# A change to a kernel

A Trainium2 kernel in Tile. Each change is traced through the code before it is run; then its result is given, and at the end why.

## The inputs

From the reference program:

~~~python
D_MODEL = 1024
BATCH = 1
SEQ = 512
DEPTH = 1
CTX_LEN = 256
GRID_W = 64
EPS = 1e-6
HG_HEADS = 4
HG_DK = 128
HG_DV = 128
HG_KDIM = HG_HEADS * HG_DK
HG_WIDTH = HG_HEADS * HG_DV
CHUNK = 32
HY_WIDTH = 512
HY_SHORT = 3
HY_EMB = 33
HY_FILTER_HIDDEN = 64
HY_FILTER_SCALE = 0.05
HY_DECAY_TARGET = 1e-2
HY_FAST_PCT = 0.3
HY_SLOW_PCT = 1.5
SPLIT_POINTS = (HG_KDIM, 2 * HG_KDIM, 3 * HG_KDIM, 3 * HG_KDIM + HG_WIDTH,
                3 * HG_KDIM + 2 * HG_WIDTH, 3 * HG_KDIM + 2 * HG_WIDTH + 3 * HY_WIDTH)
IN_WIDTH = 3 * HG_KDIM + 2 * HG_WIDTH + 3 * HY_WIDTH + 2 * D_MODEL
N_GROUPS = 4
EXPERTS_PER_GROUP = 8
TOP_K = 2
D_EXPERT = 512
kernel_name = "hybrid_hgrn2_hyena_hmoe_dit_block"
F32 = jnp.float32
~~~

The reference program's inputs, by name, type and shape:

~~~text
x: float32 [1, 512, 1024]
c: float32 [1, 1024]
ctx: float32 [1, 256, 1024]
c_ctx: float32 [1024]
ada_w: float32 [1, 1024, 6144]
ada_b: float32 [1, 6144]
norm1_g: float32 [1, 1024]
norm2_g: float32 [1, 1024]
w_in: float32 [1, 1024, 6144]
hgrn_lb: float32 [2, 2, 512]
hgrn_norm_g: float32 [1, 128]
hy_conv_w: float32 [1, 3, 1536]
hy_conv_b: float32 [1, 1536]
hy_filt_w1: float32 [1, 33, 64]
hy_filt_b1: float32 [1, 64]
hy_filt_freq1: float32 [1, 64]
hy_filt_w2: float32 [1, 64, 64]
hy_filt_b2: float32 [1, 64]
hy_filt_freq2: float32 [1, 64]
hy_filt_w3: float32 [1, 64, 1024]
hy_d: float32 [1, 512]
w_proj_a: float32 [1, 512, 1024]
w_proj_b: float32 [1, 512, 1024]
w_out: float32 [1, 1024, 1024]
moe_router_g_w: float32 [1, 1024, 4]
moe_router_g_b: float32 [1, 4]
moe_router_e_w: float32 [1, 4, 1024, 8]
moe_router_e_b: float32 [1, 4, 8]
moe_w_gate: float32 [1, 4, 8, 1024, 512]
moe_w_up: float32 [1, 4, 8, 1024, 512]
moe_w_down: float32 [1, 4, 8, 512, 1024]
final_norm_g: float32 [1024]
~~~

## The kernel

This version passes the check below. Parts that the changes do not touch are left out, as marked.

~~~python
import math
from contextlib import ExitStack
import concourse.bass as bass
import concourse.tile as tile
from concourse import mybir
from concourse.bass import ds
from concourse._compat import with_exitstack
F32 = mybir.dt.float32
F32R = mybir.dt.float32r
BF = mybir.dt.bfloat16
I32 = mybir.dt.int32
AF = mybir.ActivationFunctionType
OP = mybir.AluOpType
AX = mybir.AxisListType
P = 128
T = 512
NT = 4
TC = 256
D = 1024
KD = 8
H = 4
EPS = 1e-6
NE = 32
CAP = 64
NEXTRA = 15
NA = 19
NB = 23
NJ = 14
NU = 3
N8 = 10
FIX = 4
W1 = 8
# ... lines 33 to 35 left out
ORD = (5, 3, 2, 7, 6, 0, 4, 1)
LEAD = 2
BIG = 16
LAG = 4
ADA = 2
NV = 5
NW = 12
LK = (4, 2)
PN = ()
K0 = 12
K1 = 0
PLAN = (26, 28, 36, 38, 44, 54, 57, 62, 76, 80, 84, 94, 112)
TWO_PI_HI = 6.28125
TWO_PI_LO = 2.0 * math.pi - 6.28125
MAGIC = 12582912.0
C_ID, C_MF, C_MD, C_ONE, C_TRI, C_TOK, C_WT, C_I32, C_HALF, C_N = 0, 128, 256, 288, 416, 544, 548, 580, 612, 614
@with_exitstack
def kernel_body(ctx: ExitStack, tc: tile.TileContext, a, out, dbg=None):
    nc = tc.nc
    V, G = nc.vector, nc.gpsimd
    dbg = dbg or {}
    PSUM = bass.MemoryType.PSUM
    NOSYNC = mybir.DependencyInfo(mybir.DependencyClass.NoSync, mybir.DependencyReason.DATA)
    def dump(name, tile_ap, idx=None):
        if name in dbg:
            dst = dbg[name] if idx is None else dbg[name][idx]
            nc.sync.dma_start(dst, tile_ap)
    const = ctx.enter_context(tc.tile_pool(name="const", bufs=1))
    dram = ctx.enter_context(tc.tile_pool(name="dram", bufs=1, space=bass.MemoryType.DRAM))
    pp = ctx.enter_context(tc.tile_pool(name="pp", bufs=1, space=PSUM))
    base = ctx.enter_context(tc.tile_pool(name="base", bufs=1))
    mid = ctx.enter_context(tc.tile_pool(name="mid", bufs=1))
    front = ExitStack()
    fp = front.enter_context(tc.tile_pool(name="front", bufs=1))
    def ps_mm(shape=(P, 512)):
        return pp.tile(list(shape), F32, name="ps_mm", tag="mm", bufs=4)
    def ps_t(shape=(P, 512)):
        return pp.tile(list(shape), F32, name="ps_t", tag="t", bufs=4)
    def th(name, shape=(P, 512), dt=F32):
        return fp.tile(list(shape), dt, name=name, tag="h", bufs=NB)
    def tj(name, shape=(P, 512), dt=F32):
        return fp.tile(list(shape), dt, name=name, tag="j", bufs=NJ)
    def ts(name, shape=(P, 512), dt=F32):
        return fp.tile(list(shape), dt, name=name, tag="s", bufs=3)
    def ta(name, shape=(P, 2, 512), dt=F32):
        return mid.tile(list(shape), dt, name=name, tag="a", bufs=NA)
    def unit(name, shape, dt=F32):
        return base.tile(list(shape), dt, name=name, tag="w8", bufs=NU)
    gate, users = [None], []
    def act(o, i, f, **kw):
        r = nc.scalar.activation(o, i, f, **kw)
        if f not in (AF.Copy, AF.Identity, AF.Square):
            users.append(r)
            if gate[0] is not None:
                tc.add_manual_dep(r.ins, gate[0].ins.name, NOSYNC, reason="activation table")
        return r
    def act_set(name):
        p = nc.scalar.preload_act_table_set(name)
        for r in users:
            tc.add_manual_dep(p.ins, r.ins.name, NOSYNC, reason="activation table")
        users.clear()
        gate[0] = p
    EXPLN, SIGM, SILU = "natural_log_exp_and_others", "sigmoid_and_others", "silu_and_others"
    def mm(o, l, r, start=True, stop=True):
        nc.tensor.matmul(o, l, r, start=start, stop=stop)
    def mm3(o, l, r, start, stop):
        mm(o, l[1], r[0], start, False)
        mm(o, l[0], r[1], False, False)
        mm(o, l[0], r[0], False, stop)
    def split(view, shape):
        hi = fp.tile(list(shape), F32R, name="wh", tag="wh", bufs=2)
        lo = fp.tile(list(shape), F32R, name="wl", tag="wl", bufs=2)
        act(hi, view, AF.Copy)
        V.tensor_sub(lo, view, hi)
        return hi, lo
    def later(r):
        return tc.keep_in_program_order(r)
    cst = const.tile([P, C_N], F32, name="cst")
# ... lines 114 to 118 left out
    cT = const.tile([P, 2, KD], F32, name="cT")
# ... lines 120 to 128 left out
    eps_t = const.tile([P, 1], F32, name="eps_t")
# ... lines 130 to 146 left out
    zero = const.tile([P, 512], BF, name="zero")
    V.memset(zero, 0.0)
    def warm(n):
        p = ps_t()
        for i in range(n):
            mm(p, zero[:, 0:P], zero)
    V.tensor_copy(fw[0:33, 0, 64:P], fw[0:33, 0, 0:64])
    V.tensor_copy(fw[0:64, 1, 64:P], fw[0:64, 1, 0:64])
    pf = const.tile([P, 4], F32, name="pf")
    prm = const.tile([P, P], F32, name="prm", tag="prm")
    def cw(w, n):
        return prm[:, w * 12 + n:w * 12 + n + 1]
    def cb(n):
        return prm[:, 36 + n:37 + n]
    def hyd(n):
        return prm[:, 48 + n:49 + n]
    ng = prm[:, 68:69]
    xs_d = dram.tile([T, D], F32, name="xs_d")
    mrow_d = dram.tile([4, D], F32, name="mrow_d")
    ada_v = a["ada_w"][0].rearrange("(p k) n -> p k n", k=KD)
    w_in_v = a["w_in"][0].rearrange("(k p) n -> p k n", p=P)
    def columns2(c0, c1):
        w = unit("wi", (P, 2, KD, P))
        nc.sync.dma_start(w[:, 0], w_in_v[:, :, c0:c0 + P])
        nc.sync.dma_start(w[:, 1], w_in_v[:, :, c1:c1 + P])
        return w[:, 0], w[:, 1]
    def columns(c0):
        w = unit("wi", (P, KD, 256))
        nc.sync.dma_start(w, w_in_v[:, :, c0:c0 + 256])
        return w[:, :, 0:P], w[:, :, P:2 * P]
# ... lines 177 to 188 left out
    for k in range(KD):
        if k == NU:
            for m in range(4):
                nc.sync.dma_start(tabf[m], a["k_tabf"][:, m])
        aws.append(unit("aw", (P, 2048)))
        nc.sync.dma_start(aws[k], ada_v[:, k, 0:2048])
    firsts = columns2(2560, 3072)
    pada = ps_mm()
    def ada_row(k):
        for j in range(4):
            mm(pada[32 * j:32 * j + 32], ccs[:, k, :], aws[k][:, j * 512:(j + 1) * 512], k == 0, k == KD - 1)
    order = ExitStack()
    order.enter_context(tc.manual_schedule(engines={mybir.EngineType.PE, mybir.EngineType.DVE}))
    warm(W1)
    pz = ps_t()
    mm(pz, fw[0:33, 0], zT[0:33])
# ... lines 205 to 208 left out
    ccs = const.tile([P, KD, 32], F32, name="ccs")
    V.memset(ccs, 0.0)
    act_set(SILU)
    for j in range(2):
        act(ccs[:, :, j], cT[:, j, :], AF.Silu)
    def sin_layer(ps, b, f, nm):
        x = tj(nm + "a")
        V.tensor_scalar(x, ps, pf[:, b:b + 1], pf[:, f:f + 1], op0=OP.add, op1=OP.mult)
        n = tj(nm + "n")
        V.tensor_scalar(n, x, 1.0 / (2.0 * math.pi), MAGIC, op0=OP.mult, op1=OP.add)
        V.tensor_scalar(n, n, MAGIC, None, op0=OP.subtract)
        V.scalar_tensor_tensor(x, n, -TWO_PI_HI, x, op0=OP.mult, op1=OP.add)
        V.scalar_tensor_tensor(x, n, -TWO_PI_LO, x, op0=OP.mult, op1=OP.add)
        V.tensor_scalar(x, x, 3.1415925, -3.1415925, op0=OP.min, op1=OP.max)
        s = tj(nm + "s")
        act(s, x, AF.Sin)
        return s
# ... lines 226 to 233 left out
    h2f = sin_layer(pz, 2, 3, "f2")
    warm(W3)
    act_set(EXPLN)
    def rstd_of(x, nm, junk, n=D):
        ss = const.tile([P, 1], F32, name=nm + "s", tag="st", bufs=8)
        act(junk, x, AF.Square, accum_out=ss)
        act(ss, ss, AF.Ln, scale=1.0 / n, bias=eps_t)
        r = const.tile([P, 1], F32, name=nm + "r", tag="st", bufs=8)
        act(r, ss, AF.Exp, scale=-0.5)
        return r
    hp, hm, xn = [], [], []
    def filters(m):
        for j, (dst, nm) in enumerate(((hp, "hp"), (hm, "hm"))):
            ph = ps_t()
            mm(ph, h2f[:, m * P:(m + 1) * P], w3[:, j])
            x = tj(f"{nm}{m}")
            V.tensor_mul(x, ph, dec[m])
            dst.append(x)
    def normed(i):
        r = rstd_of(xts[i], "x", th("junk", (P, D), BF))
        xn.append(ta("xn", (P, D)))
        V.tensor_scalar(xn[i], xts[i], r, None, op0=OP.mult)
    def dft_steps(b, srcs_c, srcs_s, new, r, hold=False):
        for cs, src in ((0, srcs_c), (2, srcs_s)):
            p2 = []
            for par in range(2):
                p = ps_mm() if hold and cs and not par else ps_t()
                for aa in range(2):
                    mm(p, tabf[cs + par][:, aa, b * P:(b + 1) * P], src[par * 2 + aa], aa == 0, aa == 1)
                p2.append(p)
                if par == 0:
# ... lines 265 to 277 left out
    def dft(b, srcs_c, srcs_s, new):
        r = []
        for _ in dft_steps(b, srcs_c, srcs_s, new, r):
            pass
        return r
    def new_a():
        t = ta("spec")
        return t[:, 0], t[:, 1]
# ... lines 286 to 313 left out
    VLO = (0, 2, 4, 6)
    def turned(k, pool):
        p = pool()
        for i in range(NT):
            nc.tensor.transpose(p[:, i * P:(i + 1) * P], xn[i][:, k * P:(k + 1) * P], ident)
        return p
# ... lines 320 to 328 left out
    gc = const.tile([P, 2, KD], F32, name="gc", tag="gc")
    sc = const.tile([P, 2, KD], F32, name="sc")
    def by_k(x):
        return x.rearrange("p (j k) -> p k j", k=4)
    def shift_scale(j):
        V.tensor_add(by_k(sc[:, j]), pc[:, :, 0, :, j], by_k(prm[:, 81:89]))
        V.tensor_add(by_k(gc[:, j]), pc[:, :, 1, :, j], by_k(prm[:, 89:97]))
        V.scalar_tensor_tensor(gc[:, j], gc[:, j], 1.0, prm[:, 73:81], op0=OP.add, op1=OP.mult)
# ... lines 337 to 340 left out
    ws = [[fp.tile([P, KD, P], F32R, name=n, tag=n, bufs=2) for n in ("wh", "wl")] for w in firsts]
    pair = [ps_mm() for w in ws]
    def high(j):
        act(ws[j][0], firsts[j], AF.Copy)
    def low(j, eng):
        eng.tensor_sub(ws[j][1], firsts[j], ws[j][0])
    def partial(j, k):
        hi, lo = ws[j]
        mm3(pair[j], (hi[:, k], lo[:, k]), (hT[k][:, 0], hT[k][:, 1]), k == 0, k == KD - 1)
    raw = []
    def ready(k):
        if k + 5 < KD:
            pre.append(turned(k + 5, (ps_t, ps_mm, ps_t)[k]))
        raw.append(ts("hraw"))
        g, s = gc[:, 0, k:k + 1], sc[:, 0, k:k + 1]
        V.tensor_scalar(raw[k], pre[k], g, s, op0=OP.mult, op1=OP.add)
        hT.append(ta("hT", dt=F32R))
        act(hT[k][:, 0], pre[k], AF.Identity, scale=g, bias=s)
    def rest(k):
        (V if k in VLO else G).tensor_sub(hT[k][:, 1], raw[k], hT[k][:, 0])
# ... lines 361 to 380 left out
    def parts_of(w):
        return split(w, (P, KD, P))
    def times_x(w):
        p = ps_mm()
        for k in range(KD):
            mm3(p, (w[0][:, k], w[1][:, k]), (hT[k][:, 0], hT[k][:, 1]), k == 0, k == KD - 1)
        return p
    def times_ctx(w):
        q = ps_mm((P, TC))
        for k in range(KD):
            mm3(q, (w[0][:, k], w[1][:, k]), (hcT[k // 2][:, k % 2, 0], hcT[k // 2][:, k % 2, 1]), k == 0, k == KD - 1)
        return q
    def proj(w):
        return times_x(parts_of(w))
    def conv3(u, p, n):
        act(u, p, AF.Identity, scale=cw(1, n), bias=cb(n))
        V.scalar_tensor_tensor(u[:, 1:T], p[:, 0:T - 1], cw(0, n), u[:, 1:T], op0=OP.mult, op1=OP.add)
        V.scalar_tensor_tensor(u[:, 0:T - 1], p[:, 1:T], cw(2, n), u[:, 0:T - 1], op0=OP.mult, op1=OP.add)
# ... lines 399 to 423 left out
    def weights():
        for j in range(1, 4):
            yield from columns2(2560 + P * j, 3072 + P * j)
        for j in range(0, 4, 2):
            yield from columns(3584 + P * j)
        for h in range(4):
            yield from columns2(512 + P * h, 1024 + P * h)
            yield from columns2(1536 + P * h, P * h)
        for c in range(2):
            yield from columns(2048 + 256 * c)
# ... lines 434 to 438 left out
    def evac(n, p):
        if n < 8:
            j = n // 2
            if n % 2 == 0:
                conv3(u[j], p, j)
            else:
                x1 = tj("x1")
                conv3(x1, p, 4 + j)
                G.tensor_mul(u[j], u[j], x1)
        else:
            conv3(x0[n - 8], p, n)
    wsrc = weights()
    seq = [parts_of(next(wsrc))]
    evac(0, pair[0])
    ncx = norm_ctx()
    last = pair[1]
    def advance(n):
        nonlocal last
        p = times_x(seq.pop(0))
        seq.append(parts_of(next(wsrc)))
        evac(n - 1, last)
        last = p
# ... lines 461 to 465 left out
    last = times_x(seq.pop(0))
    seq.append(parts_of(next(wsrc)))
    ut = []
    for m in range(4):
# ... lines 470 to 479 left out
    Y = []
# ... lines 481 to 503 left out
    def new_j():
        return tj("dx"), tj("dy")
    seq.append(parts_of(next(wsrc)))
    r0 = dft(0, ut, ut, new_j)
    y0 = product(0, r0)
    evac(8, last)
    next(y0)
    last = times_x(seq.pop(0))
    seq.append(parts_of(next(wsrc)))
    next(y0)
    r1 = dft(1, ut, ut, new_j)
# ... lines 515 to 517 left out
    last = times_x(seq.pop(0))
    seq.append(parts_of(next(wsrc)))
    next(y1)
    evac(10, last)
    last = times_x(seq.pop(0))
    seq.append(parts_of(next(wsrc)))
    next(y1)
    next(y1)
    evac(11, last)
    Z, ZC, VB, VC, Q, S = {}, {}, {}, {}, {}, {}
    def gate_of(h, d, w):
        p, q = times_x(w), times_ctx(w)
        if d == 0:
            ZC[h] = tj("zc", (P, 2, TC))
        Z[d, h] = tj("z")
        act(Z[d, h], p, AF.Copy)
        V.tensor_copy(ZC[h][:, d], q)
    gate_of(0, 0, seq.pop(0))
    yb = []
    for j in range(4):
# ... lines 538 to 553 left out
        yb.append((hl[:, 0], hl[:, 1]))
    seq.append(parts_of(next(wsrc)))
    gate_of(0, 1, seq.pop(0))
    order.close()
    order.enter_context(tc.manual_schedule(engines={mybir.EngineType.PE}))
    seq.append(parts_of(next(wsrc)))
    lbc = const.tile([P, 3, 8], F32, name="lbc")
    mx = const.tile([P, 8], F32, name="lbm")
    V.tensor_max(mx, prm[:, 52:60], prm[:, 60:68])
    e01 = const.tile([P, 2, 8], F32, name="lbe")
# ... lines 564 to 570 left out
    def lb(d, h):
        return lbc[:, 0, d * 4 + h:d * 4 + h + 1]
    def oml(d, h):
        return lbc[:, 1, d * 4 + h:d * 4 + h + 1]
    smask = fp.tile([P, T + 32], F32, name="smask")
# ... lines 576 to 578 left out
    def steps_x(w, p):
        for k in range(KD):
            mm3(p, (w[0][:, k], w[1][:, k]), (hT[k][:, 0], hT[k][:, 1]), k == 0, k == KD - 1)
            yield 2
    def steps_ctx(w, q):
        for k in range(KD):
            mm3(q, (w[0][:, k], w[1][:, k]), (hcT[k // 2][:, k % 2, 0], hcT[k // 2][:, k % 2, 1]), k == 0, k == KD - 1)
            yield 1
    def following():
        seq.extend(parts_of(w) for w in [next(wsrc, None)] if w is not None)
    def value_query(h):
        w, p, q = seq.pop(0), ps_mm(), ps_mm((P, TC))
# ... lines 591 to 616 left out
    def gate_steps(h, d):
        w, p, q = seq.pop(0), ps_mm(), ps_mm((P, TC))
        yield from steps_x(w, p)
        Z[d, h] = tj("z")
        act(Z[d, h], p, AF.Copy)
        yield from steps_ctx(w, q)
        following()
        if d == 0:
            ZC[h] = tj("zc", (P, 2, TC))
        V.tensor_copy(ZC[h][:, d], q)
    gr = []
    def readout_gates():
        for n in range(4):
            w, p = seq.pop(0), ps_mm()
            yield from steps_x(w, p)
            following()
            x = tj("g")
            act(x, p, AF.Copy)
            gr.append(x)
    def sig_head(h):
        act_set(SIGM)
        sgc = th("sgc", (P, 2, TC))
        act(sgc, ZC[h], AF.Sigmoid)
        act(ZC[h], ZC[h], AF.Sigmoid, scale=-1.0)
        sg = []
        for d in range(2):
            sg.append(th("sg"))
            act(sg[d], Z[d, h], AF.Sigmoid)
            act(Z[d, h], Z[d, h], AF.Sigmoid, scale=-1.0)
        act_set(EXPLN)
        for d in range(2):
            act(sgc[:, d], sgc[:, d], AF.Ln, scale=oml(d, h), bias=lb(d, h))
            act(sg[d], sg[d], AF.Ln, scale=oml(d, h), bias=lb(d, h))
        return sgc, sg
    at = fp.tile([P, 4, P], F32, name="at", tag="at")
    atd = fp.tile([P, 4, 32], F32, name="atd")
# ... lines 653 to 681 left out
    def r4(x):
        return x.rearrange("p (b l c) -> p b l c", l=4, c=32)
    def r16(x):
        return x.rearrange("p (j c) -> p j c", c=32)
    def gla(d, h, lf):
# ... lines 687 to 699 left out
        E = const.tile([P, 4, 4], F32, name="E", tag="E", bufs=2)
# ... lines 701 to 711 left out
        F = const.tile([P, 4, 16], F32, name="F", tag="F", bufs=2)
# ... lines 713 to 732 left out
        KU = th("KU")
# ... lines 734 to 825 left out
    def readout(h):
        ot, sq = late.pop(0)
        act(sq, sq, AF.Ln, bias=eps_t)
        act(sq, sq, AF.Exp, scale=-0.5)
        V.tensor_mul(ot, ot, sq)
        O[h] = ot
    O, late = {}, []
    def fill(h):
        yield from value_query(h)
        if h < 3:
            for d in range(2):
                yield from gate_steps(h + 1, d)
        else:
            yield from readout_gates()
    PLACES = PLAN
    at_, pos = [], 0
    for h in range(4):
# ... lines 843 to 847 left out
        for cost in fill(h):
            pos += cost
            while at_ and at_[0][0] <= pos:
                _, hh, c = at_.pop(0)
                next(c, None)
                if late:
                    readout(hh)
    while at_:
        _, hh, c = at_.pop(0)
        next(c, None)
    if late:
# ... lines 859 to 861 left out
    def branch_cols(j, c0):
        w = unit("wp", (P, 4, 512))
        nc.sync.dma_start(w, wp_v[j][:, :, c0:c0 + 512])
        return [w[:, :, i * P:(i + 1) * P] for i in range(4)]
    def times_y(w, y):
        p = ps_mm()
        for k in range(4):
            mm3(p, (w[0][:, k], w[1][:, k]), y[k], k == 0, k == 3)
        return p
    ada = dict(n=0, loads=[], full=[])
    def ada_load():
        n = ada["n"]
        ada["n"] += 1
        if n < 2 * KD:
            c0 = 2048 + 2048 * (n // KD)
            ws = [th("ada") for j in range(4)]
            for j in range(4):
                nc.sync.dma_start(ws[j], ada_v[:, n % KD, c0 + j * 512:c0 + (j + 1) * 512])
            ada["loads"].append((n, ws))
    def ada_step():
        n, ws = ada["loads"].pop(0)
        half, k = divmod(n, KD)
        if k == 0:
            ada["acc"] = [th("acc") for j in range(4)]
        for w, acc in zip(ws, ada["acc"]):
            if k == 0:
                V.tensor_scalar(acc, w, ccs[:, k, 0:1], None, op0=OP.mult)
            else:
                V.scalar_tensor_tensor(acc, w, ccs[:, k, 0:1], acc, op0=OP.mult, op1=OP.add)
        if k == KD - 1:
            ada["full"].append((ada["acc"], half))
        ada_load()
    def ada_end():
        if not ada["full"]:
            return
        acc, half = ada["full"].pop(0)
        c0 = 2048 + 2048 * half
        brow = th("brow")
        G.memset(brow, 0.0)
# ... lines 901 to 905 left out
        V.scalar_tensor_tensor(mr, p, float(P), brow, op0=OP.mult, op1=OP.add)
        nc.scalar.dma_start(mrow_d.rearrange("m (j n) -> (m j) n", n=512)[4 * half:4 * half + 4], mr[0:128:32])
    def halves(hi, lo, w):
        act(hi, w, AF.Copy)
        V.tensor_sub(lo, w, hi)
        return hi, lo
    def gates():
        wg, wb = {}, {}
        def gate_cols(j, n):
            if j < 2:
                wg[j, n] = columns((5120, 4096)[j] + n * P)
        gate_cols(0, 0)
        for j in range(2):
            wb[j, 0] = branch_cols(1 - j, 0)
            for n in range(8):
# ... lines 921 to 930 left out
                if n == 3:
                    wb[j, 4] = branch_cols(1 - j, 4 * P)
    act_set(SIGM)
    order.enter_context(tc.manual_schedule(engines={mybir.EngineType.PE, mybir.EngineType.DVE}))
    for i in range(ADA):
# ... lines 936 to 938 left out
    def advance(f, y=None):
        p = f(seq.pop(0)) if y is None else f(seq.pop(0), y)
        seq.extend(w for w in [next(gsrc, None)] if w is not None)
        return p
    ya, gb = [], []
# ... lines 944 to 964 left out
    def out_raw(kk, hf):
        w = unit("wo", (P, 4, 512))
        nc.sync.dma_start(w, w_out_v[:, 4 * kk:4 * kk + 4, hf * 512:(hf + 1) * 512])
        return w
    def row(m, tile_):
        nc.gpsimd.dma_start(tile_, mrow_d[m:m + 1, :].to_broadcast([P, D]))
# ... lines 971 to 974 left out
    c0 = const.tile([P, 36], F32, name="c0")
    nc.sync.dma_start(c0[:, 0:4], a["moe_router_g_b"].to_broadcast([P, 4]))
    nc.sync.dma_start(c0[:, 4:36], a["moe_router_e_b"].rearrange("o g e -> o (g e)").to_broadcast([P, 32]))
    L = const.tile([P, NT, 36], F32, name="L")
    ss = const.tile([P, 2, NT], F32, name="ss")
    mk = const.tile([P, 3, KD], F32, name="mk")
    mp = const.tile([P, 3, KD], F32, name="mp")
# ... lines 982 to 988 left out
        for hf in range(2):
# ... lines 990 to 1008 left out
    def mixed(n):
        hl = ta("mix", dt=F32R)
        act(hl[:, 0], es[n], AF.Copy)
        V.tensor_sub(hl[:, 1], es[n], hl[:, 0])
        mix.append((hl[:, 0], hl[:, 1]))
# ... lines 1014 to 1033 left out
    mixed(7)
    act_set(EXPLN)
    raw1 = [out_raw(kk, 1) for kk in range(2)]
    xacc = []
# ... lines 1038 to 1056 left out
    def steps(g, n=KD):
        for i in range(n):
            next(g)
# ... lines 1060 to 1078 left out
    def next_wo1():
        k = len(wo1)
        if k < 6:
            hl = tj("woh", dt=F32R), tj("wol", dt=F32R)
        else:
            hl = fp.tile([P, 2, 512], F32R, name="wo", tag=("wh", "wl")[k - 6], bufs=2)
            hl = hl[:, 0], hl[:, 1]
        w = raw1[k // 4][:, k % 4]
        G.tensor_mul(w, w, gt1[1])
        wo1.append(halves(*hl, w))
    def beside(o, r):
        steps(o, 4)
        next(r)
        steps(o, 2)
        next(r)
        steps(o, 2)
# ... lines 1095 to 1099 left out
    V.tensor_scalar(ss[:, 0], ss[:, 0], 1.0 / D, EPS, op0=OP.mult, op1=OP.add)
    wsrc = [a["moe_w_gate"][0].rearrange("g j (p k) f -> (g j) p k f", k=8),
            a["moe_w_up"][0].rearrange("g j (p k) f -> (g j) p k f", k=8),
            a["moe_w_down"][0].rearrange("g j (p k) d -> (g j) p k d", k=4)]
    def fetch_a(u, e, half):
        w = [ta("ew", (P, 2, 512)) for i in range(2)]
        for i in range(2):
            nc.sync.dma_start(w[i], wsrc[u][e][:, 4 * half + 2 * i:4 * half + 2 * i + 2])
        return [w[i // 2][:, i % 2] for i in range(4)]
    AA = const.tile([P, 2, NT, NE], BF, name="AA", tag="prm")
    A, A1 = AA[:, 0], AA[:, 1]
    gm3 = const.tile([P, 3, NT], F32, name="gm3", tag="gc")
    gm, m12 = gm3[:, 0], gm3[:, 1:3]
    rs = fp.tile([P, 512], F32, name="rs", tag="at")
# ... lines 1114 to 1149 left out
    def finish(i):
        yield from router(i, 1)
        r = const.tile([P, 1], F32, name="r2", tag="st", bufs=8)
# ... lines 1153 to 1180 left out
    next(f[1])
    for n in range(KD - LEAD):
        steps(g[2], 1)
        steps(g[3], 1)
        if n < 2:
            next(f[1])
        if n == 2:
            for _ in ro[0]:
                next(ro[1], None)
            next(f[0])
            next(f[1])
    steps(g[3], LEAD - 1)
    next(f[2])
    steps(g[3], 1)
    next(f[2])
    next(f[2])
    next(f[3])
    steps(ro[2], R2)
    next(f[3])
    next(f[3])
    for _ in ro[3]:
        next(ro[2], None)
    warm(W4)
    pq = ps_t((P, NT + 1, NE))
    mm(pq, zero[:, 0:P], zero[:, 0:(NT + 1) * NE], True, False)
    mm(pq[:, 0:NT], tri_b, A, False, False)
    for i in range(NT):
        mm(pq[:, i + 1:], one_b, A[:, i:i + 1].to_broadcast([P, NT - i, NE]), False, i == NT - 1)
    dump("L", L)
    front.close()
    stream = ctx.enter_context(tc.tile_pool(name="stream", bufs=1, reuse_waits="tile"))
    post = ctx.enter_context(tc.tile_pool(name="post", bufs=1, reuse_waits="tile"))
    def pt_(name, shape, tag=None, bufs=1, dt=F32):
        return post.tile(list(shape), dt, name=name, tag=tag or name, bufs=bufs)
    def unit2(name, shape, n):
        if n < NV:
            return stream.tile(list(shape), F32, name=name, tag="va", bufs=NV)
        return post.tile(list(shape), F32, name=name, tag="vb", bufs=N8 - NV)
    gt2 = ta("gt2", (P, D))
    iota = pt_("iota", (P, T))
    G.iota(iota, pattern=[[1, T]], base=1, channel_multiplier=0, allow_small_or_imprecise_dtypes=True)
    next(f[2])
    next(f[3])
    row(3, gt2)
    i32 = cst[:, C_I32:C_I32 + 32]
    def rt(name, shape, dt=F32):
        return pt_(name, [P] + list(shape), dt=dt)
    def one_hot(pl, n, apart=False):
        oh = pt_("oh", (P, NT, 4, CAP), "oh", 1, F32R)
        for i, k in [(i, 1) for i in range(NT)] if apart else [(0, NT)]:
            V.tensor_tensor(oh[:, i:i + k, 0:n], iota[:, None, None, 0:CAP].to_broadcast([P, k, n, CAP]),
                            pl[:, i:i + k, :, None].to_broadcast([P, k, n, CAP]), op=OP.is_equal)
        return oh
    place = rt("place", (NT, NE))
    V.scalar_tensor_tensor(place, pq[:, 0:NT], 1.0, A, op0=OP.add, op1=OP.mult)
    oh0 = one_hot(place[:, :, 0:4], 4, True)
    order.close()
    cnt = rt("cnt", (NE,))
    V.tensor_copy(cnt, pq[:, NT])
    eg = rt("eg", (NT, 4))
    V.tensor_tensor(eg, L[:, :, 0:4], gm[:, :, None].to_broadcast([P, NT, 4]), op=OP.subtract)
    act(eg, eg, AF.Exp)
    ptop = rt("ptop", (NT,))
    V.tensor_reduce(ptop, eg, axis=AX.X, op=OP.add)
    V.reciprocal(ptop, ptop)
    W = rt("W", (2, NT))
    V.tensor_sub(W[:, 1], m12[:, 1], m12[:, 0])
    act(W[:, 1], W[:, 1], AF.Exp)
    V.tensor_scalar(W[:, 0], W[:, 1], 1.0, None, op0=OP.add)
    V.reciprocal(W[:, 0], W[:, 0])
    V.tensor_mul(W[:, 0], W[:, 0], ptop)
    V.tensor_mul(W[:, 1], W[:, 0], W[:, 1])
    aux = rt("aux", (NT, NE, 2))
    V.tensor_copy(aux[:, :, :, 0], cst[:, C_TOK:C_TOK + 4][:, :, None].to_broadcast([P, NT, NE]))
    t1 = pt_("t1", [P, NT, NE], "r32", 2)
    V.tensor_tensor(t1, A1, W[:, 0][:, :, None].to_broadcast([P, NT, NE]), op=OP.mult)
    t2 = pt_("t2", [P, NT, NE], "r32", 2)
    V.tensor_tensor(t2, A, A1, op=OP.subtract)
    V.tensor_tensor(t2, t2, W[:, 1][:, :, None].to_broadcast([P, NT, NE]), op=OP.mult)
    V.tensor_add(aux[:, :, :, 1], t1, t2)
    act_set(SILU)
    ring = [0]
    swap = {}
    def expert(s):
        if s < FIX:
            return s
        if s not in swap:
            swap[s] = nc.values_load(ids[0:1, s:s + 1], engines=[mybir.EngineType.SP], min_val=0, max_val=NE - 1)
        return swap[s]
    def fetch(u, e, half):
        k = 4 if u < 2 else 2
        n = ring[0] % (NU + N8)
        ring[0] += 1
        w = unit("ew", (P, k, 2048 // k)) if n < NU else unit2("ew", (P, k, 2048 // k), n - NU)
        ks = slice(k * half, k * half + k)
        if isinstance(e, int):
            nc.sync.dma_start(w, wsrc[u][e][:, ks])
        else:
            nc.sync.dma_start(w, wsrc[u][ds(e, 1)].rearrange("o p k f -> (o p) k f")[:, ks])
        return [w[:, i] for i in range(k)]
    def load2(u, j):
        r = [[], []]
        for half in range(2):
            for hh in range(2):
                r[hh] += early[hh] if u == 1 and half == 1 and j == 0 else fetch(u, expert(2 * j + hh), half)
        return r
    def slot_info(oh, sel, auxs):
        p = ps_t((P, 2))
        for hh in range(2):
            for i in range(NT):
                mm(p[64 * hh:64 * hh + 64], oh[:, i, sel[hh]].bitcast(F32), auxs[hh][:, i, :], i == 0, i == NT - 1)
        si = pt_("si", (P, 4), "si", 4)
        V.tensor_copy(si[:, 0:2], p)
        return si
    def spread(si, half=None):
        o = pt_("ohw", (P, T), "ohw", 2, F32R)
        if half is None:
            V.tensor_scalar(o, iota, si[:, 0:1], None, op0=OP.is_equal)
        else:
            V.tensor_scalar(o, iota, si[:, 0:1], half, op0=OP.is_equal, op1=OP.mult)
        return o
    def gather(oh, n, xg, ks):
        for k in range(*ks, 2):
            p = ps_t((P, 2, 4, CAP))
            for j in range(2):
                for i in range(NT):
                    for part in (1, 0):
                        mm(p[:, j, 0:n], hh2[i][part][:, k + j::8], oh[:, i, 0:n], i == 0 and part == 1,
                           i == NT - 1 and part == 0)
            for j in range(2):
                g, s = (mp[:, m, k + j:k + j + 1] for m in (1, 0))
                for m in range(0, n, 2):
                    w = min(2, n - m)
                    o = xg[m // 2][:, k + j, 0:w * CAP].rearrange("p (a b) -> p a b", b=CAP)
                    if m == 0:
                        act(o, p[:, j, m:m + w], AF.Identity, scale=g, bias=s)
                    else:
                        V.tensor_scalar(o, p[:, j, m:m + w], g, s, op0=OP.mult, op1=OP.add)
    def infos(oh, q):
        return [slot_info(oh, (2 * m, 2 * m + 1), [aux[:, :, 4 * q + 2 * m + hh] for hh in range(2)])
                for m in range(2)]
    def prepare(q):
        oh = one_hot(place[:, :, 4 * q:4 * q + 4], 4)
        xg = [ta("xg", (P, KD, P)) for m in range(2)]
        gather(oh, 4, xg, (0, KD))
        return list(zip(xg, infos(oh, q)))
    def hidden(j, xg, more=None, xe=None):
        gu, ge = [], []
        for u in range(2):
            w = load2(u, j)
            p = ps_mm()
            for k in range(KD):
                if k == 4 and more is not None:
                    more()
                    more = None
                for hh in range(2):
                    mm(p[64 * hh:64 * hh + 64], xg[:, k, 64 * hh:64 * hh + 64], w[hh][k], k == 0, k == KD - 1)
            gu.append(p)
            if xe is not None:
                ge.append(one_mm(xe, w[0]))
        hd = pt_("hd", (P, 512), "hid", 1)
        act(hd, gu[0], AF.Silu)
        V.tensor_mul(hd, hd, gu[1])
        return hd if xe is None else (hd, one_hidden(ge))
    def turn(hd):
        p = ps_t((P, 4, P))
        for k in range(4):
            nc.tensor.transpose(p[:, k], hd[:, k::4], ident)
        hT = pt_("hT", (P, 4, P), "hT", 1)
        act(hT, p, AF.Copy)
        return hT
    def parts(yf, n):
        yh, yl = ta("yh", dt=F32R), ta("yl", dt=F32R)
        for hf in range(n):
            act(yh[:, hf], yf[:, hf], AF.Copy)
            G.tensor_sub(yl[:, hf], yf[:, hf], yh[:, hf])
        return yh, yl
    def down(j, hT, si, he=None, sie=None):
        w = load2(2, j)
        py = [ps_mm() for hf in range(2)]
        for k in range(4):
            for hf in range(2):
                for hh in range(2):
                    mm(py[hf][64 * hh:64 * hh + 64], hT[:, k, 64 * hh:64 * hh + 64],
                       w[hh][k][:, hf * 512:(hf + 1) * 512], k == 0, k == 3)
        yf = ta("y")
        for hf in range(2):
            V.scalar_tensor_tensor(yf[:, hf], py[hf], si[:, 1:2], gt2[:, hf * 512:(hf + 1) * 512],
                                   op0=OP.mult, op1=OP.mult)
        yh, yl = parts(yf, 2)
        if he is not None:
            one_add(sie, *one_down(he, w[0], sie))
        return si, yh, yl
    def add(i, hf, ow, yh, yl):
        p = ps_t()
        mm(p, ow[:, i * P:(i + 1) * P], yl, True, False)
        mm(p, ow[:, i * P:(i + 1) * P], yh, False, True)
        xs = xacc[i][:, hf * 512:(hf + 1) * 512]
        V.tensor_add(xs, xs, p)
    def add_back(si, yh, yl):
        ow = spread(si)
        for i in range(NT):
            for hf in range(2):
                add(i, hf, ow, yh[:, hf], yl[:, hf])
    def one_gather(pl, au):
        oh = one_hot(pl, 1)
        xe = ta("xe", (P, KD, P))
        gather(oh, 1, [xe], (0, KD))
        return xe, slot_info(oh, (0, 0), [au, au])
    def one_mm(xe, w):
        p = ps_mm((P, P, 2))
        for k in range(KD):
            for hh in range(2):
                mm(p[64 * hh:64 * hh + 64], xe[:, k, 0:CAP],
                   w[k].rearrange("p (c k) -> p c k", k=4)[:, :, 2 * hh:2 * hh + 2], k == 0, k == KD - 1)
        return p
    def one_hidden(ge):
        t = ta("he").rearrange("p a b -> p (a b)")
        hd, hT = t[:, 0:256].rearrange("p (c k) -> p c k", k=2), t[:, 256:512].rearrange("p (k a b) -> p k a b", k=2, a=2)
        act(hd, ge[0], AF.Silu)
        V.tensor_mul(hd, hd, ge[1])
        p = ps_t((P, 2, 2, CAP))
        for k in range(2):
            nc.tensor.transpose(p[:, k], hd[:, :, k], ident)
        act(hT, p, AF.Copy)
        return hT
    def one_down(hT, w, si):
        py = ps_mm()
        for k in range(4):
            for hf in range(2):
                mm(py[64 * hf:64 * hf + 64], hT[:, k % 2, k // 2], w[k][:, hf * 512:(hf + 1) * 512], k == 0, k == 3)
        yf = ta("y")
        for hf in range(2):
            r = slice(64 * hf, 64 * hf + 64)
            V.scalar_tensor_tensor(yf[r, 0], py[r], si[r, 1:2], gt2[r, hf * 512:(hf + 1) * 512],
                                   op0=OP.mult, op1=OP.mult)
        return parts(yf, 1)
    def one_add(si, yh, yl):
        for hf in range(2):
            ow = spread(si, cst[:, C_HALF + hf:C_HALF + hf + 1])
            for i in range(NT):
                add(i, hf, ow, yh[:, 0], yl[:, 0])
    def extra(n):
        q = pt_("q", (P, NT, NE), "r32", 2)
        V.tensor_scalar(q[:, 0], xo[:, 1], n, None, op0=OP.is_le)
        V.scalar_tensor_tensor(q[:, 0], xo[:, 2], n, q[:, 0], op0=OP.is_gt, op1=OP.mult)
        s = pt_("s", (P, 4), "xs", 1)
        V.scalar_tensor_tensor(q[:, 1], q[:, 0], 1.0, idf, op0=OP.mult, op1=OP.mult, accum_out=s[:, 0:1])
        V.tensor_scalar(q[:, 1], xo[:, 1], n, -1.0, op0=OP.subtract, op1=OP.add)
        V.scalar_tensor_tensor(q[:, 2], q[:, 1], float(CAP), q[:, 0], op0=OP.mult, op1=OP.mult, accum_out=s[:, 1:2])
        ei = pt_("ei", (P, 1), "ei", 1, I32)
        V.tensor_copy(ei, s[:, 0:1])
        e = nc.values_load(ei[0:1, 0:1], engines=[mybir.EngineType.SP], min_val=0, max_val=NE - 1)
        t = pt_("t", (P, NT, NE), "r32", 2)
        au = pt_("au", (P, NT, 2), "xau", 1)
        pl = pt_("pl", (P, NT, 1), "xpl", 1)
        qb = q[:, 0][:, None, :].to_broadcast([P, NT, NE])
        V.tensor_copy(au[:, :, 0], aux[:, :, 0, 0])
        V.tensor_tensor(t, aux[:, :, :, 1], qb, op=OP.mult)
        V.tensor_reduce(au[:, :, 1], t, axis=AX.X, op=OP.add)
        V.tensor_tensor(t, place, qb, op=OP.mult)
        V.tensor_reduce(pl[:, :, 0], t, axis=AX.X, op=OP.add)
        V.tensor_scalar(pl, pl, s[:, 1:2], None, op0=OP.add)
        xe, si = one_gather(pl, au)
        ge = [one_mm(xe, fetch(u, e, 0) + fetch(u, e, 1)) for u in range(2)]
        one_add(si, *one_down(one_hidden(ge), fetch(2, e, 0) + fetch(2, e, 1), si))
    xgs = [ta("xg", (P, KD, P)) for m in range(2)]
    gather(oh0, 4, xgs, (0, 4))
    hd = hidden(0, xgs[0], lambda: gather(oh0, 4, xgs, (4, KD)))
    ready = list(zip(xgs, infos(oh0, 0)))
    cm = rt("cm", (NE,))
    V.scalar_tensor_tensor(cm, i32, float(FIX), cnt, op0=OP.is_ge, op1=OP.mult)
    tm = rt("tm", (2,))
    sel = rt("sel", (2, NE))
    V.tensor_reduce(tm[:, 0:1], cm, axis=AX.X, op=OP.max)
    V.tensor_scalar(cm, cm, tm[:, 0:1], -64.0, op0=OP.is_ge, op1=OP.mult)
    V.tensor_add(cm, cm, i32)
    V.tensor_reduce(tm[:, 1:2], cm, axis=AX.X, op=OP.min)
    V.tensor_scalar(sel[:, 0], cm, tm[:, 1:2], None, op0=OP.is_equal)
    V.tensor_scalar(sel[:, 1], sel[:, 0], -1.0, 1.0, op0=OP.mult, op1=OP.add)
    def exchange(x, n, nm):
        sb, nb = (sel[:, m][:, None, :].to_broadcast([P, n, NE]) for m in range(2))
        t = pt_("t", (P, NT, NE), "r32", 2)[:, 0:n]
        v = rt(nm, (n, 2))
        V.tensor_tensor(t, x, sb, op=OP.mult)
        V.tensor_reduce(v[:, :, 0], t, axis=AX.X, op=OP.add)
        V.tensor_copy(v[:, :, 1], x[:, :, BIG])
        V.tensor_tensor(t, sb, v[:, :, 1:2].to_broadcast([P, n, NE]), op=OP.mult)
        V.tensor_tensor(x, x, nb, op=OP.mult)
        V.tensor_tensor(x, x, t, op=OP.add)
        V.tensor_copy(x[:, :, BIG], v[:, :, 0])
    idf = rt("idf", (NE,))
    V.tensor_copy(idf, i32)
    exchange(idf[:, None, :], 1, "xi")
    ids = rt("ids", (NE,), I32)
    V.tensor_copy(ids, idf)
    exchange(place, NT, "xp")
    exchange(aux[:, :, :, 1], NT, "xa")
    exchange(cnt[:, None, :], 1, "xc")
    V.tensor_scalar(cnt[:, BIG:BIG + 1], cnt[:, BIG:BIG + 1], -float(CAP), None, op0=OP.add)
    xo = rt("xo", (3, NE))
    V.tensor_scalar(xo[:, 0], cnt, float(CAP), None, op0=OP.is_gt)
    for m in range(2, T // CAP):
        V.scalar_tensor_tensor(xo[:, 0], cnt, float(m * CAP), xo[:, 0], op0=OP.is_gt, op1=OP.add)
    one_n = rt("one_n", (NE,), BF)
    V.memset(one_n, 1.0)
    V.tensor_tensor_scan(xo[:, 2], one_n, xo[:, 0], 0.0, op0=OP.mult, op1=OP.add)
    V.tensor_sub(xo[:, 1], xo[:, 2], xo[:, 0])
    nxi = rt("nxi", (1,), I32)
    V.tensor_copy(nxi, xo[:, 2, NE - 1:NE])
    def fetch_last(hf):
        r = []
        for hh in range(2):
            n = ring[0] % (NU + N8)
            ring[0] += 1
            r.append(unit("ew", (P, 4, 512)) if n < NU else unit2("ew", (P, 4, 512), n - NU))
        src = [wsrc[2][ds(expert(NE - 2 + hh), 1)].rearrange("o p k f -> (o p) k f") for hh in range(2)]
        for k in range(0, 4, LK[hf]):
            for hh in range(2):
                nc.sync.dma_start(r[hh][:, k:k + LK[hf]], src[hh][:, k:k + LK[hf], hf * 512:(hf + 1) * 512])
        return r
    JB = BIG // 2
    xg, si = ready.pop(0)
    y, be, bs = None, None, None
    for j in range(NE // 2):
        if j % 2 == 1 and j < NE // 2 - 1:
            ready += prepare((j + 1) // 2)
        if j == JB - 1:
            pb_ = rt("pb_", (NT, 1))
            V.tensor_scalar(pb_, place[:, :, BIG:BIG + 1], -float(CAP), None, op0=OP.add)
            be, bs = one_gather(pb_, aux[:, :, BIG])
        if j == NE // 2 - 1:
            break
        hT = turn(hd)
        if y is not None:
            add_back(*y)
        if j == JB:
            y = down(j, hT, si, he, bs)
        else:
            y = down(j, hT, si)
        xg, si = ready.pop(0)
        if j + 1 == JB:
            hd, he = hidden(j + 1, xg, xe=be)
        else:
            hd = hidden(j + 1, xg)
    fgr = ta("fgr", (P, D))
    nc.sync.dma_start(fgr[0:1], a["final_norm_g"][None, :])
    wd = [fetch_last(hf) for hf in range(2)]
    add_back(*y)
    V.tensor_scalar(place[:, :, BIG], place[:, :, BIG], -float(CAP), None, op0=OP.add)
    nx = rt("nx", (1,))
    V.memset(nx, -1.0)
    rv = nc.values_load(nxi[0:1, 0:1], min_val=0, max_val=NEXTRA)
    with tc.If(rv > 0):
        with tc.For_i(0, NEXTRA, 1):
            V.tensor_scalar(nx, nx, 1.0, None, op0=OP.add)
            extra(nx)
    act_set(EXPLN)
    order.enter_context(tc.manual_schedule(engines={mybir.EngineType.PE, mybir.EngineType.DVE}))
    V.tensor_scalar(fgr[0:1], fgr[0:1], float(P), None, op0=OP.mult)
    fg = [ps_mm() for hf in range(2)]
    for hf in range(2):
        mm(fg[hf], ones_m[0:1], fgr[0:1, hf * 512:(hf + 1) * 512])
    fs = ta("fs")[:, 0]
    act(fs, fg[0], AF.Copy)
    hT = turn(hd)
    ow = spread(si).bitcast(F32)
    yf = ta("y")
    sf = const.tile([P, 2, NT], F32, name="sf", tag="ss")
    o = [ta("o", (P, D)) for i in range(NT)]
    py = [ps_mm() for hf in range(2)]
    def last_down(hf, ks):
        for k in ks:
            for hh in range(2):
                mm(py[hf][64 * hh:64 * hh + 64], hT[:, k, 64 * hh:64 * hh + 64], wd[hf][hh][:, k], k == 0, k == 3)
    def scaled(hf):
        V.scalar_tensor_tensor(yf[:, hf], py[hf], si[:, 1:2], gt2[:, hf * 512:(hf + 1) * 512],
                               op0=OP.mult, op1=OP.mult)
    def half_of(x, hf):
        return x[:, hf * 512:(hf + 1) * 512]
    def last_add(i, hf):
        xs = half_of(xacc[i], hf)
        V.tensor_add(xs, xs, ps[i])
        act(half_of(o[i], hf), xs, AF.Square, accum_out=sf[:, hf, i:i + 1])
        if hf == 0:
            G.tensor_mul(xs, xs, fs)
    def normed(i):
        r = const.tile([P, 1], F32, name="r3", tag="st", bufs=8)
        act(r, sf[:, 1, i:i + 1], AF.Ln, scale=1.0 / D, bias=sf[:, 0, i:i + 1])
        act(r, r, AF.Exp, scale=-0.5)
        if i in PN:
            G.tensor_scalar(half_of(o[i], 0), half_of(xacc[i], 0), r, None, op0=OP.mult)
        else:
            act(half_of(o[i], 0), half_of(xacc[i], 0), AF.Copy, scale=r)
        V.scalar_tensor_tensor(half_of(o[i], 1), half_of(xacc[i], 1), r, fg[1], op0=OP.mult, op1=OP.mult)
        nc.sync.dma_start(out[0, i * P:(i + 1) * P], o[i])
    warm(K0)
    ps = [ps_t() for i in range(NT)]
    last_down(0, range(4))
    scaled(0)
    yh, yl = ta("yh", dt=F32R)[:, 0], ta("yl", dt=F32R)[:, 0]
    act(yh, yf[:, 0], AF.Copy)
    G.tensor_sub(yl, yf[:, 0], yh)
    last_down(1, range(2))
    last_down(1, range(2, 4))
    for i in range(NT):
        mm(ps[i], ow[:, i * P:(i + 1) * P].bitcast(F32R), yh, True, False)
        mm(ps[i], ow[:, i * P:(i + 1) * P].bitcast(F32R), yl, False, True)
    for i in range(3):
        last_add(i, 0)
    scaled(1)
    last_add(3, 0)
    V.tensor_scalar(sf[:, 0], sf[:, 0], 1.0 / D, EPS, op0=OP.mult, op1=OP.add)
    for i in range(NT):
        mm(ps[i], ow[:, i * P:(i + 1) * P], yf[:, 1])
    for i in range(NT):
        last_add(i, 1)
        if i > 0:
            normed(i - 1)
    normed(NT - 1)
    order.close()
_INS = ['x', 'c', 'ctx', 'c_ctx', 'ada_w', 'ada_b', 'norm1_g', 'norm2_g', 'w_in', 'hgrn_lb', 'hgrn_norm_g',
        'hy_conv_w', 'hy_conv_b', 'hy_filt_w1', 'hy_filt_b1', 'hy_filt_freq1', 'hy_filt_w2', 'hy_filt_b2',
        'hy_filt_freq2', 'hy_filt_w3', 'hy_d', 'w_proj_a', 'w_proj_b', 'w_out', 'moe_router_g_w',
        'moe_router_g_b', 'moe_router_e_w', 'moe_router_e_b', 'moe_w_gate', 'moe_w_up', 'moe_w_down',
        'final_norm_g']
def constants():
    import numpy as np
    from ml_dtypes import bfloat16 as bf
    f = np.float32
    p = np.arange(P)
    cst = np.zeros((P, C_N), f)
    cst[:, C_ID:C_ID + P] = np.eye(P)
    cst[:, C_MF:C_MF + P] = p[:, None] <= p[None, :]
    cst[:, C_MD:C_MD + 32] = p[:, None] % 32 >= np.arange(32)[None, :]
    cst[:, C_ONE:C_ONE + P] = 1.0 / P
    cst[:, C_TRI:C_TRI + P] = p[:, None] < p[None, :]
    cst[:, C_TOK:C_TOK + 4] = np.arange(4)[None, :] * P + p[:, None] + 1
    cst[:, C_I32:C_I32 + 32] = np.arange(32)[None, :]
    cst[:, C_HALF] = p < 64
    cst[:, C_HALF + 1] = p >= 64
    cst[:, C_WT:C_WT + NE] = NE - np.arange(NE)[None, :]
    q = D // 4
    om = (f(1.0) / np.power(f(10000.0), np.arange(q, dtype=f) / f(q), dtype=f)).astype(f)
    def emb(n):
        g = (np.arange(n, dtype=f)[:, None] * om[None, :]).astype(np.float64)
        return np.concatenate([np.sin(g), np.cos(g)], axis=1).astype(f)
    t = np.arange(T)
    e = emb(8)
    parts = []
    for _ in range(3):
        parts.append(e.astype(bf))
        e = e - parts[-1].astype(f)
    hot = (np.arange(8)[:, None] == t[None, :] // 64).astype(bf)
    row = np.stack([np.concatenate(parts), np.concatenate([hot] * 3)], axis=1)
    cpos = emb(64)[p % 64]
    order = np.concatenate([2 * np.arange(256), 2 * np.arange(256) + 1])
    tl = np.linspace(0.0, 1.0, T, dtype=f)
    bands = 16
    ang = ((f(2.0 * math.pi) * np.arange(T, dtype=f) / f(T))[:, None]
           * np.linspace(1e-4, bands - 1, bands, dtype=f)[None, :]).astype(np.float64)
    z = np.concatenate([tl[:, None], np.cos(ang), -np.sin(ang)], axis=1).astype(f)
    z = np.ascontiguousarray(z[order].T)
    dl = np.abs(np.linspace(math.log(1e-2) / 1.5, math.log(1e-2) / 0.3, 512, dtype=f))
    dec = np.exp((-tl[:, None] * dl[None, :]).astype(np.float64)).astype(f)[order].reshape(4, P, 512)
    fr = (2 * np.arange(256) + 1)[:, None]
    te = 2 * np.arange(256)[None, :]
    th = [((fr * (te + s)) % 2048) * (np.pi / 1024.0) for s in (0, 1)]
    mats = [np.cos(th[0]), np.cos(th[1]), np.sin(th[0]), np.sin(th[1])]
    tabf = np.stack([m.T.reshape(2, P, 256).transpose(1, 0, 2) for m in mats], axis=1).astype(f)
    tabi = np.stack([(m / 512.0).reshape(2, P, 256).transpose(1, 0, 2) for m in mats], axis=1).astype(f)
    return {k: np.ascontiguousarray(v) for k, v in
            dict(k_cst=cst, k_row=row, k_cpos=cpos, k_z=z, k_dec=dec, k_tabf=tabf, k_tabi=tabi).items()}
def build(nc, inputs, dbg_shapes=None):
    import numpy as _np
    arrays, aps = {}, {}
    for name in _INS:
        arrays[f"in_{name}_dram"] = _np.ascontiguousarray(inputs[name])
    for name, v in constants().items():
        arrays[f"in_{name}_dram"] = v
    for key, v in arrays.items():
        aps[key[3:-5]] = nc.dram_tensor(key, v.shape, mybir.dt.from_np(v.dtype), kind="ExternalInput").ap()
    out = nc.dram_tensor("out_0_dram", (1, T, D), F32, kind="ExternalOutput").ap()
    dbg = {k: nc.dram_tensor(f"dbg_{k}", s, F32, kind="ExternalOutput").ap() for k, s in (dbg_shapes or {}).items()}
    with tile.TileContext(nc) as tc:
        kernel_body(tc, aps, out, dbg)
    return arrays
def kernel(**inputs):
    import concourse.bacc as _bacc
    from concourse.bass_utils import run_bass_kernel_spmd as _run
    nc = _bacc.Bacc("TRN2", target_bir_lowering=False, num_devices=1)
    arrays = build(nc, inputs)
    r = _run(nc, [arrays], core_ids=[0])
    return r.results[0]["out_0_dram"]
~~~

## The check

Each version is built for the chip and then run in the instruction-level simulator with its race detector on. The run must end, and the outputs must be finite and agree with the reference within bounds. A version can fail by a data race, a semaphore race, a deadlock, NaN or inf, wrong values, a read of memory that it has not written, or a refusal by the build. The simulator fills memory that was never written with NaN and refuses most reads of bytes that still belong to an earlier tile. Tile gives a tile its slot at its first write; tiles of one tag take their slots in the order in which the code first writes them, while other ready work may be reordered; a deadlock over slots is found when the kernel is built.

## Change 1, to the kernel above

~~~diff
--- before.py
+++ after.py
@@ -1324,10 +1324,10 @@
         xg = [ta("xg", (P, KD, P)) for m in range(2)]
         gather(oh, 4, xg, (0, KD))
         return list(zip(xg, infos(oh, q)))
-    def hidden(j, xg, more=None, xe=None):
+    def hidden(j, xg, more=None, xe=None, ws=None):
         gu, ge = [], []
         for u in range(2):
-            w = load2(u, j)
+            w = load2(u, j) if ws is None else ws[u]
             p = ps_mm()
             for k in range(KD):
                 if k == 4 and more is not None:
@@ -1442,8 +1442,16 @@
         V.tensor_reduce(pl[:, :, 0], t, axis=AX.X, op=OP.add)
         V.tensor_scalar(pl, pl, s[:, 1:2], None, op0=OP.add)
         xe, si = one_gather(pl, au)
-        ge = [one_mm(xe, fetch(u, e, 0) + fetch(u, e, 1)) for u in range(2)]
-        one_add(si, *one_down(one_hidden(ge), fetch(2, e, 0) + fetch(2, e, 1), si))
+        def matrix(u):
+            r = []
+            for half in range(2):
+                k = 4 if u < 2 else 2
+                w = wd[u % 2][half].rearrange("p a b -> p (a b)").rearrange("p (k f) -> p k f", k=k)
+                nc.sync.dma_start(w, wsrc[u][ds(e, 1)].rearrange("o p k f -> (o p) k f")[:, k * half:k * half + k])
+                r += [w[:, i] for i in range(k)]
+            return r
+        ge = [one_mm(xe, matrix(u)) for u in range(2)]
+        one_add(si, *one_down(one_hidden(ge), matrix(2), si))
     xgs = [ta("xg", (P, KD, P)) for m in range(2)]
     gather(oh0, 4, xgs, (0, 4))
     hd = hidden(0, xgs[0], lambda: gather(oh0, 4, xgs, (4, KD)))
@@ -1488,17 +1496,15 @@
     V.tensor_sub(xo[:, 1], xo[:, 2], xo[:, 0])
     nxi = rt("nxi", (1,), I32)
     V.tensor_copy(nxi, xo[:, 2, NE - 1:NE])
+    def last_units():
+        n = ring[0] % (NU + N8)
+        ring[0] += 1
+        return unit("ew", (P, 4, 512)) if n < NU else unit2("ew", (P, 4, 512), n - NU)
     def fetch_last(hf):
-        r = []
-        for hh in range(2):
-            n = ring[0] % (NU + N8)
-            ring[0] += 1
-            r.append(unit("ew", (P, 4, 512)) if n < NU else unit2("ew", (P, 4, 512), n - NU))
         src = [wsrc[2][ds(expert(NE - 2 + hh), 1)].rearrange("o p k f -> (o p) k f") for hh in range(2)]
         for k in range(0, 4, LK[hf]):
             for hh in range(2):
-                nc.sync.dma_start(r[hh][:, k:k + LK[hf]], src[hh][:, k:k + LK[hf], hf * 512:(hf + 1) * 512])
-        return r
+                nc.sync.dma_start(wd[hf][hh][:, k:k + LK[hf]], src[hh][:, k:k + LK[hf], hf * 512:(hf + 1) * 512])
     JB = BIG // 2
     xg, si = ready.pop(0)
     y, be, bs = None, None, None
@@ -1509,8 +1515,6 @@
             pb_ = rt("pb_", (NT, 1))
             V.tensor_scalar(pb_, place[:, :, BIG:BIG + 1], -float(CAP), None, op0=OP.add)
             be, bs = one_gather(pb_, aux[:, :, BIG])
-        if j == NE // 2 - 1:
-            break
         hT = turn(hd)
         if y is not None:
             add_back(*y)
@@ -1519,14 +1523,17 @@
         else:
             y = down(j, hT, si)
         xg, si = ready.pop(0)
+        if j + 1 == NE // 2 - 1:
+            break
         if j + 1 == JB:
             hd, he = hidden(j + 1, xg, xe=be)
         else:
             hd = hidden(j + 1, xg)
     fgr = ta("fgr", (P, D))
     nc.sync.dma_start(fgr[0:1], a["final_norm_g"][None, :])
-    wd = [fetch_last(hf) for hf in range(2)]
-    add_back(*y)
+    wl = [load2(u, NE // 2 - 1) for u in range(2)]
+    wd = [[last_units() for hh in range(2)] for hf in range(2)]
+    ids_last = [expert(NE - 2 + hh) for hh in range(2)]
     V.tensor_scalar(place[:, :, BIG], place[:, :, BIG], -float(CAP), None, op0=OP.add)
     nx = rt("nx", (1,))
     V.memset(nx, -1.0)
@@ -1535,16 +1542,19 @@
         with tc.For_i(0, NEXTRA, 1):
             V.tensor_scalar(nx, nx, 1.0, None, op0=OP.add)
             extra(nx)
-    act_set(EXPLN)
+    for hf in range(2):
+        fetch_last(hf)
     order.enter_context(tc.manual_schedule(engines={mybir.EngineType.PE, mybir.EngineType.DVE}))
     V.tensor_scalar(fgr[0:1], fgr[0:1], float(P), None, op0=OP.mult)
+    ow = spread(si).bitcast(F32)
     fg = [ps_mm() for hf in range(2)]
     for hf in range(2):
         mm(fg[hf], ones_m[0:1], fgr[0:1, hf * 512:(hf + 1) * 512])
     fs = ta("fs")[:, 0]
     act(fs, fg[0], AF.Copy)
+    hd = hidden(NE // 2 - 1, xg, lambda: add_back(*y), ws=wl)
+    act_set(EXPLN)
     hT = turn(hd)
-    ow = spread(si).bitcast(F32)
     yf = ta("y")
     sf = const.tile([P, 2, NT], F32, name="sf", tag="ss")
     o = [ta("o", (P, D)) for i in range(NT)]
@@ -1574,7 +1584,6 @@
             act(half_of(o[i], 0), half_of(xacc[i], 0), AF.Copy, scale=r)
         V.scalar_tensor_tensor(half_of(o[i], 1), half_of(xacc[i], 1), r, fg[1], op0=OP.mult, op1=OP.mult)
         nc.sync.dma_start(out[0, i * P:(i + 1) * P], o[i])
-    warm(K0)
     ps = [ps_t() for i in range(NT)]
     last_down(0, range(4))
     scaled(0)
~~~

### Trace

**Step 1. Hunks in order.**
- `hidden` gains `ws`. With it set, the weights come from `ws[u]` in place of `load2`.
- `extra` drops six `fetch` calls. `matrix(u)` writes DMA data into views of `wd[u % 2][half]`.
- `fetch_last` no longer makes tiles. `last_units` makes them from tags `w8`, `va` and `vb`.
- The loop's `break` moves down, so `turn(hd)`, `add_back`, `down` and `ready.pop` run for j=14, and the break then precedes `hidden(15)`.
- Before the `If`: `wl` (8 units), `wd` (4 units) and `ids_last` are added, and `add_back(*y)` is removed.
- After the `If`: `fetch_last`, `spread(si)`, `fg`, `fs`, then `hidden(15, xg, lambda: add_back(*y), ws=wl)`, `act_set(EXPLN)` and `turn(hd)`. `warm(K0)` is removed.

**Step 2. Loop end.** Does each expert pair still run once? At j=14 in the new loop, `down(14)` gives y, `ready.pop(0)` gives the xg and si of pair 15, and j+1 = 15 = NE//2-1 breaks. The old loop ran `hidden(15)` at j=14 and broke at j=15 before `turn`. `prepare(7)` at j=13 supplied pairs 14 and 15, so `ready` holds exactly one entry at that pop. Pair 15 is finished after the `If`. The arithmetic is complete.

**Step 3. Weight ring.** Is there room for 12 live units? The ring length is NU+N8 = 3+10 = 13. `load2` makes 4 fetches for each u (the `early` branch needs j==0), so `wl` takes 8, and `last_units` is called 4 times, giving 12 consecutive ring positions of 13. No tag exceeds its bufs: w8 has 3, va 5 and vb 5. The older holders are the units of `down(14)` and `hidden(14)` and the last unit of `down(13)`, whose readers come earlier in the code. `extra` now draws no ring units, so the loop needs no thirteenth. The count fits.

**Step 4. `matrix` views and ordering.** Each `wd` tile is (P,4,512), or 2048 elements. Flattened with k=4 it gives f=512; with k=2, f=1024. The slices `k*half:k*half+k` cover 8 rows for u<2 and 4 rows for u=2, as `fetch` did. `matrix(2)` overwrites `wd[0]` after `one_mm` on u=0 read it; Tile tracks that write-after-read. The next trip's write sits behind the back-edge barrier. `fetch_last` later rewrites `wd[hf][hh]` in full: LK = (4,2) gives k ranges 0:4, then 0:2 and 2:4. The final pass therefore reads final weights even when the `If` is not taken.

**Step 5. Registers and new names.** `expert(30)` and `expert(31)` are already in `swap` from `load2(0, 15)`, before the `If`, so the values used afterwards do not depend on the branch. `wd` is a closure name, bound before `extra` is called. `ow = spread(si)` uses the popped si of pair 15. It takes one `ohw` buffer of two; `add_back` inside `hidden` takes the other. That fits.

**Step 6. PSUM tag `mm`, 4 bufs.** The tail makes fg0, fg1, gu0, gu1, py0 and py1. fg0 ends with `act(fs, fg[0])`, and fg1 lives until `normed`. At gu1 the live set is fg1, gu0 and gu1, with fg0 released. py0 and py1 take the slots freed by fg0 or the gu pair. Slots come from a free pool: gt2 is held in tag `a` while dozens of tiles pass it, which a strict rotation could not allow. This closes.

**Step 7. Tag `a`, 19 bufs, lasting residents.** Which tiles stay live through the expert phase? `gt2` is one. `xacc[i]` (four of [P,1024] fp32, 4 KiB each) and `hh2[i][part]` (eight, read as `[:, k+j::8]` beside an F32R operand, 4 KiB each) come from partly unseen lines. Could they sit elsewhere? After `front.close()` the large tags are: `a` 19×4 = 76 KiB, `w8` 3×8 = 24, and va plus vb 10×8 = 80, or 180 KiB. `post` adds iota 2, oh 4, ohw 4, hd 2, hT 2 and several smaller tiles. Of about 208 KiB, nothing like another 48 KiB remains, so these twelve are in `a`. The residents are 4+8+1 = 13, leaving 6.

**Step 8. Test of that count on the passing code.** At j=0: two `xgs` plus `early` (2 calls × 2 `ew` tiles) make 6. At j=7: two xg, `xe`, yf, yh and yl make 6. At j=8: xg9, yh, yl, then yf, yh and yl from `one_down` make 6. Each peak reaches 19 exactly, which agrees with 13 residents and NA = 19.

**Step 9. The same tag inside the new `extra`.** What is live when the `If` is entered?
- The 13 residents: `gather` in `extra` reads hh2, `one_down` reads gt2, and `add` updates xacc.
- `fgr`, loaded before the `If` and read after it.
- `xg` of pair 15, whose only reader is `hidden(15)`, after the `If`.
- yh and yl of `down(14)`, whose only reader is `add_back(*y)`, now in that `hidden`.

That is 17, leaving 2. The old version had run `hidden(15)` and `add_back(*y)` before the branch, so it held 14 and left 5.

**Step 10. One trip of `extra`.** `xe` takes slot 18. `he` takes slot 19; its first write waits for the `one_mm` results. After both `one_mm`, xe is released, and yf takes its slot. After the `one_down` matmuls, he is released, and yh takes its slot at `act(yh[:, hf], yf[:, hf], AF.Copy)`. Next comes `G.tensor_sub(yl[:, hf], yf[:, hf], yh[:, hf])`, the first write of yl, which reads both yf and yh. Three tiles must be live together: 17+3 = 20 against 19.

**Step 11. Can anything free a slot?** yf is released only after this subtract, and yh only after `one_add`. xg, the old yh and yl, and fgr are released only after the `If` block: its instructions are scheduled as a unit and cannot interleave with outside work, and the last readers of these tiles first write PSUM tiles of tags `mm` and `t`, which follow the block's tiles of those tags in the order of the code. Reordering does not help. The body is traced regardless of the runtime count, so the cycle exists even for inputs that need no extra trip.

**Step 12. Remaining places.** The tail itself has room, because hh2 is released after the `If`. Removing `warm(K0)` drops only throwaway matmuls on a scratch bank. Silu in `hidden(15)` precedes `act_set(EXPLN)`.

**Step 13. Weighing.** The slot shortage in tag `a` is met when the kernel is built, ahead of any value or race question. It rests on the residents count, inferred by space and matched by three peaks. The forecast is a deadlock over slots at the first write of yl in `extra`.

Verdict before the run: it deadlocks (chance of passing: 12 in 100).

### Result

The version deadlocked.

~~~text
DeadlockException: Deadlock detected!
Tile xe_8250 (needed by I-8206, BassTileConditionalBlock from kernel.py::1541) is waiting for a slot of tag 'a' of pool 'mid' (bufs=19); only 17 of that tag's slots are held (by fgr_8147, gt2_4814, h2h_4679, h2h_4683, h2h_4817, h2h_4823, h2l_4680, h2l_4684, h2l_4818, h2l_4824, xacc_4309, xacc_4311, xacc_4313, xacc_4315, xg_7815, yh_8141, yl_8142), but this control-flow block can't start until as many are free as its body uses.
If the tiles on a line above must be live at the same time, raise bufs= for their tag or give some of them another tag.
  line 1681, in kernel: arrays = build(nc, inputs)
  line 1674, in build: with tile.TileContext(nc) as tc:
~~~

## Trying a fix

Steps 9 to 11 found this fault. The message's 17 held slots of tag 'a' include fgr_8147, xg_7815, yh_8141 and yl_8142, and the block waiting for xe_8250 finds two free of 19. A repair must fit the body's five tiles to the free slots: loading fgr later gives three, and half-used tiles can share.

~~~diff
--- before.py
+++ after.py
@@ -1351,5 +1351,6 @@
         return hT
     def parts(yf, n):
-        yh, yl = ta("yh", dt=F32R), ta("yl", dt=F32R)
+        yh = ta("yh", dt=F32R)
+        yh, yl = (yh, ta("yl", dt=F32R)) if n == 2 else (yh[:, 0:1], yh[:, 1:2])
         for hf in range(n):
             act(yh[:, hf], yf[:, hf], AF.Copy)
@@ -1410,5 +1411,5 @@
             for hf in range(2):
                 mm(py[64 * hf:64 * hf + 64], hT[:, k % 2, k // 2], w[k][:, hf * 512:(hf + 1) * 512], k == 0, k == 3)
-        yf = ta("y")
+        yf = pt_("ye", (P, 1, 512), "hid", 1)
         for hf in range(2):
             r = slice(64 * hf, 64 * hf + 64)
@@ -1530,6 +1531,4 @@
         else:
             hd = hidden(j + 1, xg)
-    fgr = ta("fgr", (P, D))
-    nc.sync.dma_start(fgr[0:1], a["final_norm_g"][None, :])
     wl = [load2(u, NE // 2 - 1) for u in range(2)]
     wd = [[last_units() for hh in range(2)] for hf in range(2)]
@@ -1543,4 +1542,6 @@
             V.tensor_scalar(nx, nx, 1.0, None, op0=OP.add)
             extra(nx)
+    fgr = ta("fgr", (P, D))
+    nc.sync.dma_start(fgr[0:1], a["final_norm_g"][None, :])
     for hf in range(2):
         fetch_last(hf)
~~~

Before the block 16 slots of tag 'a' stay held. The body makes xe, he and one tile for both yh and yl, so even the sum of three fits 19. The yf of one_down takes the free hid slot, whose earlier hd was consumed by turn, at unchanged size. The remaining risk is that wd is first written inside the block and used after it, which the shortage may have hidden. Chance of passing: 69 in 100.

The patched version passed the check.

The pass confirms that the slots now suffice and that `wd` may be first written inside the block; the version was not run on a chip. The patch cures the shortage while `xg`, `yh` and `yl` still cross the block. It gives up the load of `fgr` ahead of the block, and the separate tiles of `one_down`, also in `down(JB)`. The hunks ran together, so none is proven necessary alone. Nothing printed shows whether the inputs of the check take the `If`, so the pass does not by itself show that the values computed inside the block are right.

## Why change 1 failed

The rule comes from the message: a control-flow block starts only when each tag of its body's tiles has as many free slots as the body uses, beyond those that its tiles already hold, as `gt2` does here. Holders whose last use lies behind the block cannot be released first where that use has to follow the block, as here, where the last readers first write PSUM tiles of tags `mm` and `t` after the block's tiles of those tags. Before the change, `hidden(15)` and `add_back(*y)` ran ahead of the `If`; only `fgr` and the lasting residents crossed it, which left five slots.

On a chip. The build stops while the instructions are being ordered, so no program exists and nothing reaches a chip.

The trace in hindsight. Steps 7 to 11 decided it, with the residents, the crossing tiles and the three tiles live at once. The place of the stop, in steps 10 and 13, is off: the trace put it at the first write of `yl`, while the message stops the whole block at its start, naming `xe`. Step 7 inferred the places of `xacc` and `hh2` from space because their lines are left out; the printed holders confirm it. Step 6 closed on a free pool inferred from `gt2`. Step 11's point that the runtime count does not matter fits a stop at build. The ring count of 12 in 13 also stands in the patched version.

To carry over. When more tiles come to be held across a control-flow block, as when a last use is moved from before a Tile `If` to after it, count the slots of each tag that are held across the block and compare what is left with the further slots of that tag that the body uses, even if the block rarely runs. The runs do not show whether that use is all five tiles of the body of change 1 or only those live at once: two free slots are too few for either count.
